# A change to a kernel

A Trainium2 kernel in Tile. Each change is traced through the code before it is run; then its result is given, and at the end why.

## The inputs

From the reference program:

~~~python
D_MODEL = 1024
BATCH = 1
SEQ = 512
DEPTH = 1
GRID_W = 64
CTX_LEN = 256
D_CONV = 1024
CONV_WIDTH = 31
N_HEADS = 8
QK_NOPE = 128
QK_ROPE = 64
V_DIM = 128
Q_LORA = 384
KV_LORA = 256
ROPE_THETA = 10000.0
Q_BLOCK = 128
ATTN_SCALE = (QK_NOPE + QK_ROPE) ** -0.5
D_FF = ((8 * D_MODEL // 3 + 255) // 256) * 256
EPS = 1e-6
_OFF_Q = 2 * D_CONV
_OFF_KV = _OFF_Q + Q_LORA
_OFF_KR = _OFF_KV + KV_LORA
_OFF_GATE = _OFF_KR + QK_ROPE
D_IN = _OFF_GATE + 2 * D_MODEL
kernel_name = "hybrid_conformer_mla_dit_block"
_first_inputs = setup_inputs
_narrow_inputs = setup_inputs
~~~

The reference program's inputs, by name, type and shape:

~~~text
x: float32 [1, 512, 1024]
c: float32 [1, 1024]
ctx: float32 [1, 256, 1024]
c_ctx: float32 [1024]
w_mod: float32 [1, 1024, 6144]
b_mod: float32 [1, 6144]
g_mix: float32 [1, 1024]
g_ffn: float32 [1, 1024]
w_in: float32 [1, 1024, 4800]
g_q: float32 [1, 384]
g_kv: float32 [1, 256]
w_uq: float32 [1, 384, 1536]
w_ukv: float32 [1, 256, 2048]
w_o_mla: float32 [1, 1024, 1024]
w_dw: float32 [1, 31, 1024]
b_dw: float32 [1, 1024]
ln_g: float32 [1, 1024]
ln_b: float32 [1, 1024]
w_pw: float32 [1, 1024, 1024]
w_out: float32 [1, 1024, 1024]
w_13: float32 [1, 1024, 5632]
w_2: float32 [1, 2816, 1024]
g_final: float32 [1024]
~~~

## The kernel

This version passes the check below.

~~~python
import itertools
from contextlib import ExitStack, contextmanager
import numpy as np
import concourse.bass as bass
import concourse.tile as tile
from concourse import mybir
from concourse._compat import with_exitstack
F32 = mybir.dt.float32
F32R = mybir.dt.float32r
AF = mybir.ActivationFunctionType
ALU = mybir.AluOpType
AX = mybir.AxisListType
ET = mybir.EngineType
PSUM = bass.MemoryType.PSUM
P = 128
D = 1024
KD = D // P
S = 512
C = 256
H = 8
TAPS = 31
PAD = TAPS // 2
FF = 2816
KF = FF // P
EPS = 1e-6
TAPS_LATER = 3000
WB = 512
GA = 4
CA = (0, 2, 3, 3, 3, 3, 3, 3)
CB = (6, 5, 5, 5, 5, 5, 5, 8)
G1 = (1, 3, 3, 3, 3, 3, 3, 3)
POOL_LO = (1, 2, 3)
G2 = (6, 5)
NB0 = 2
NB1 = 7
W_BUFS = 6
CQ = 4
CONV1 = 18
LO_P = (1, 1, 0)
WK_AT = (1, 4)
MODS = (3, 3, 3)
MCOLS = (2, 4, 7)
POOL_TAPS = (31, 0, 31, 0, 31, 0, 31, 0)
PE_KC = (2, 2, 2, 2, 2, 2, 2, 2)
WARM = (34, 9, 3)
SCALE = (128 + 64) ** -0.5
VEC = {}
_off = 0
for _n, _w in (("c", 8), ("cc", 8), ("b_mod", 48), ("g_mix", 8), ("g_ffn", 8), ("g_q", 3), ("g_kv", 2),
               ("b_dw", 8), ("ln_g", 8), ("ln_b", 8), ("g_final", 8), ("w_dw", 8 * TAPS)):
    VEC[_n] = (_off, _off + _w)
    _off += _w
NVEC = _off
@with_exitstack
def block_kernel(ctx: ExitStack, tc: tile.TileContext, I, out):
    nc = tc.nc
    pe, act, dve, pool, sp = nc.tensor, nc.scalar, nc.vector, nc.gpsimd, nc.sync
    cp = ctx.enter_context(tc.tile_pool(name="cp", bufs=1))
    wp = ctx.enter_context(tc.tile_pool(name="wp", bufs=3))
    ap = ctx.enter_context(tc.tile_pool(name="ap", bufs=60))
    tp = ctx.enter_context(tc.tile_pool(name="tp", bufs=3))
    sm = ctx.enter_context(tc.tile_pool(name="sm", bufs=4))
    bp = ctx.enter_context(tc.tile_pool(name="bp", bufs=4))
    pp = ctx.enter_context(tc.tile_pool(name="pp", bufs=1, space=PSUM))
    count = [0]
    def nm(s):
        count[0] += 1
        return f"{s}{count[0]}"
    @contextmanager
    def later(offset):
        tc.cur_priority += offset
        yield
        tc.cur_priority -= offset
    def slot(dt=F32, n=512):
        return ap.tile([P, n], dt, tag="act", name=nm("a"))
    def temp(n=512, dt=F32):
        return tp.tile([P, n], dt, tag="tmp", name=nm("t"))
    def small(n, tag="sm"):
        return sm.tile([P, n], F32, tag=f"{tag}{n}", name=nm("s"))
    def pair():
        return (bp.tile([P, 512], F32R, tag="ph", name=nm("ph"), bufs=3),
                bp.tile([P, 512], F32R, tag="pl", name=nm("pl"), bufs=3))
    def split_scaled(src, hi, lo):
        act.activation(hi, src, AF.Copy, scale=SCALE)
        dve.scalar_tensor_tensor(out=lo, in0=src, scalar=SCALE, in1=hi.bitcast(F32), op0=ALU.mult, op1=ALU.subtract)
    def split(src, hi, lo):
        act.copy(hi, src)
        dve.tensor_tensor(out=lo, in0=src, in1=hi.bitcast(F32), op=ALU.subtract)
    def load_w(src, n=1024):
        raw = wp.tile([P, n], F32, tag="wr", name=nm("wr"))
        sp.dma_start(out=raw, in_=src)
        return raw
    def w_slots(n):
        return tuple([wp.tile([P, WB], F32R, tag=t, name=nm(t), bufs=W_BUFS)[:, 0:min(WB, n - a)] for a in range(0, n, WB)]
                     for t in ("wh", "wl"))
    def wc(tiles, o, n=P):
        return tiles[o // WB][:, o % WB:o % WB + n]
    def w_hi(w, raw):
        for i, h in enumerate(w[0]):
            act.copy(h, raw[:, i * WB:i * WB + h.shape[-1]])
    def w_lo(w, raw, eng=None):
        for i, (h, l) in enumerate(zip(*w)):
            (eng or dve).tensor_tensor(out=l, in0=raw[:, i * WB:i * WB + h.shape[-1]], in1=h.bitcast(F32), op=ALU.subtract)
    def split_w(raw, n=1024, eng=None):
        w = w_slots(n)
        w_hi(w, raw)
        w_lo(w, raw, eng)
        return w
    def wtile(src, n=1024):
        return split_w(load_w(src, n), n)
    def mm3(ps, wh, wl, ah, al, first, last):
        pe.matmul(ps, lhsT=wh, rhs=ah, start=first, stop=False)
        pe.matmul(ps, lhsT=wh, rhs=al, start=False, stop=False)
        pe.matmul(ps, lhsT=wl, rhs=ah, start=False, stop=last)
    def gemm(ps, w, acts, sl=slice(None)):
        wh, wl = w
        n = len(acts)
        for k, (ah, al) in enumerate(acts):
            mm3(ps, wc(wh, k * P), wc(wl, k * P), ah[:, sl], al[:, sl], k == 0, k == n - 1)
    vec = cp.tile([P, NVEC], F32, name="vec")
    sp.dma_start(out=vec, in_=I["vec"])
    cst = cp.tile([P, 1152], F32, name="cst")
    ident, cos_t, sin_t = cst[:, 0:128], cst[:, 128:640], cst[:, 640:1152]
    stackr = cp.tile([P, 512], F32R, name="stackr")
    def v(name, i=None, n=1):
        a, b = VEC[name]
        return vec[:, a:b] if i is None else vec[:, a + i:a + i + n]
    ones = cp.tile([P, P], F32, name="ones")
    dve.memset(ones, 1.0)
    mhalf = cp.tile([P, 4], F32, name="mhalf")
    dve.memset(mhalf, -0.5)
    sc = cp.tile([P, 16], F32, name="sc")
    act.activation(sc, vec[:, 0:16], AF.Silu)
    bm1 = cp.tile([P, 16], F32, name="bm1")
    dve.tensor_scalar(out=bm1[:, 0:8], in0=v("b_mod", 8, 8), scalar1=1.0, scalar2=None, op0=ALU.add)
    dve.tensor_scalar(out=bm1[:, 8:16], in0=v("b_mod", 32, 8), scalar1=1.0, scalar2=None, op0=ALU.add)
    wdw = cp.tile([P, KD * TAPS], F32, name="wdw")
    dve.tensor_scalar(out=wdw, in0=v("w_dw"), scalar1=0.5, scalar2=None, op0=ALU.mult)
    modc = cp.tile([P, 32], F32, name="modc")
    def rstd_cols(ps, n, nb):
        var = small(nb, "var")
        dve.tensor_scalar(out=var, in0=ps, scalar1=1.0 / n, scalar2=EPS, op0=ALU.mult, op1=ALU.add)
        r = small(nb, "rst")
        pool.tensor_tensor(out=r, in0=var, in1=mhalf[:, 0:nb], op=ALU.pow)
        return r
    def spread(r, nb, psp):
        dg = temp(nb * P)
        dve.tensor_tensor(
            out=dg.rearrange("p (b j) -> p b j", b=nb),
            in0=ident.unsqueeze(1).to_broadcast([P, nb, P]),
            in1=r.unsqueeze(2).to_broadcast([P, nb, P]), op=ALU.mult)
        bc = psp(nb * P)
        pe.matmul(bc, lhsT=ones, rhs=dg, start=True, stop=True)
        return bc
    def colsum(ps, sq, nb, first, last):
        for b in range(nb):
            pe.matmul(ps[:, b:b + 1], lhsT=sq[:, b * P:(b + 1) * P], rhs=ones[:, 0:1],
                      start=first and b == 0, stop=last and b == nb - 1)
    def ps_x(n=512):
        return pp.tile([P, 512], F32, tag="x", name=nm("px"), bufs=4)[:, 0:n]
    def ps_s():
        return pp.tile([P, 1024], F32, tag="s", name=nm("ps"), bufs=2)
    hx = [(slot(F32R), slot(F32R)) for _ in range(KD)]
    def wide():
        return bp.tile([P, 768], F32, tag="p", name=nm("p"))
    def mod_steps(c, after, acc):
        acc += [slot(), slot()]
        for kc in range(8):
            for e in range(2):
                md = wide()[:, 0:512]
                dve.tensor_copy(out=md[:, 0:1], in_=after[:, 0:1])
                sp.dma_start(out=md, in_=I["w_mod25"][c, kc, :, e * 512:e * 512 + 512])
                if kc:
                    dve.scalar_tensor_tensor(out=acc[e], in0=md, scalar=sc[:, kc:kc + 1], in1=acc[e], op0=ALU.mult, op1=ALU.add)
                else:
                    dve.tensor_scalar(out=acc[e], in0=md, scalar1=sc[:, kc:kc + 1], scalar2=None, op0=ALU.mult)
                yield
    def mod_chunk(c, after):
        acc = []
        pump(mod_steps(c, after, acc), 99)
        return acc
    def mod_cols(c, acc):
        ps = ps_x(8)
        for i in range(8):
            pe.matmul(ps[:, i:i + 1], lhsT=acc[i // 4][:, (i % 4) * P:(i % 4 + 1) * P], rhs=ones[:, 0:1], start=True, stop=True)
        col = modc[:, c * 8:c * 8 + 8]
        dve.tensor_tensor(out=col, in0=ps, in1=bm1[:, 8:16] if c == 2 else v("b_mod", 16 + c * 8, 8), op=ALU.add)
        if c == 0:
            dve.tensor_scalar(out=col, in0=col, scalar1=0.5, scalar2=None, op0=ALU.mult)
        elif c == 2:
            dve.tensor_tensor(out=col, in0=col, in1=v("g_ffn", 0, 8), op=ALU.mult)
    xs, mods, wq, hcs, mcs = [], [], [], [], []
    def load_mod(k):
        t = [slot() for _ in range(4)]
        for j in range(4):
            sp.dma_start(out=t[j], in_=I["w_mod01"][k, :, 2 * j:2 * j + 2, :])
        mods.append(t)
        t = wide()
        sp.dma_start(out=t, in_=I["w_q"][k])
        wq.append(t)
    ab = (ps_s(), ps_s())
    accx = [ab[j // 2][:, (j % 2) * 512:(j % 2) * 512 + 512] for j in range(4)] + [ps_x(), ps_x()]
    tiny = ps_x
    def slab(k, kc):
        return mods[k][kc // 2][:, (kc % 2) * 256:(kc % 2) * 256 + 256]
    gm, sss = [], {}
    def gemv(k, a, b):
        if a == 0:
            gm.append(bp.tile([P, 512], F32, tag="ph", name=nm("gm"), bufs=3)[:, 0:256] if PE_KC[k] < 8 else None)
        for kc in range(a, min(b, 8 - PE_KC[k])):
            if kc == 0:
                dve.tensor_scalar(out=gm[k], in0=slab(k, kc), scalar1=sc[:, kc:kc + 1], scalar2=None, op0=ALU.mult)
            else:
                dve.scalar_tensor_tensor(out=gm[k], in0=slab(k, kc), scalar=sc[:, kc:kc + 1],
                                         in1=gm[k], op0=ALU.mult, op1=ALU.add)
    def mod_sum(k, m=None, n=0):
        ps = tiny(2)
        for j in range(2):
            ops = [(slab(k, kc), sc[:, kc:kc + 1]) for kc in range(8 - n, 8)]
            if m is not None:
                ops.append((m, ones[:, 0:1]))
            for i, (l, r) in enumerate(ops):
                pe.matmul(ps[:, j:j + 1], lhsT=l[:, j * P:(j + 1) * P], rhs=r, start=i == 0, stop=i == len(ops) - 1)
        return ps
    def warm(n):
        ps = tiny(P)
        for _ in range(n):
            pe.matmul(ps, lhsT=ones, rhs=ones, start=True, stop=True)
    def shift_scale(k, ps):
        ss = small(2, "ss")
        dve.tensor_scalar(out=ss[:, 0:1], in0=ps[:, 0:1], scalar1=v("b_mod", k), scalar2=None, op0=ALU.add)
        dve.tensor_scalar(out=ss[:, 1:2], in0=ps[:, 1:2], scalar1=bm1[:, k:k + 1], scalar2=v("g_mix", k),
                          op0=ALU.add, op1=ALU.mult)
        return ss
    def pump(it, n):
        for _ in range(n):
            if next(it, it) is it:
                break
    def ctx_steps():
        for k in range(KD):
            for kc in range(KD):
                act.activation(slab(k, kc), slab(k, kc), AF.Copy, scale=sc[:, 8 + kc:9 + kc])
                if kc == KD - 1:
                    ctx_sum(k)
                yield
    def ctx_sum(k):
        md = mods[k]
        for i, j in ((0, 1), (2, 3), (0, 2)):
            pool.tensor_tensor(out=md[i], in0=md[i], in1=md[j], op=ALU.add)
        if k % 2 == 0:
            mcs.append(slot())
        pool.tensor_tensor(out=mcs[-1][:, k % 2 * 256:k % 2 * 256 + 256], in0=md[0][:, 0:256], in1=md[0][:, 256:512], op=ALU.add)
    kva, qa, kvac, cw = [], [], [], []
    conv, o_t = [None] * KD, [None] * H
    def mm_steps(ps, w, acts):
        wh, wl = w
        n = len(acts)
        for k, (ah, al) in enumerate(acts):
            a_, b_ = wc(wh, k * P), wc(wl, k * P)
            for i, (l, r) in enumerate(((a_, ah), (a_, al), (b_, ah))):
                pe.matmul(ps, lhsT=l, rhs=r, start=k == 0 and i == 0, stop=k == n - 1 and i == 2)
                yield
    def conv_steps(i, wg=None, wa=None):
        u = bp.tile([P, S + 2 * PAD], F32, tag="u", name=nm("u"), bufs=4)
        yield u
        ps = ps_x()
        yield from mm_steps(ps, wg or wtile(I["w_in"][3 + KD + i]), hx)
        sg = temp()
        act.activation(sg, ps, AF.Tanh, scale=0.5)
        ps = ps_x()
        yield from mm_steps(ps, wa or wtile(I["w_in"][3 + i]), hx)
        pool.memset(u[:, 0:PAD], 0.0)
        pool.memset(u[:, PAD + S:], 0.0)
        dve.scalar_tensor_tensor(out=u[:, PAD:PAD + S], in0=sg, scalar=1.0, in1=ps, op0=ALU.add, op1=ALU.mult)
    def conv_taps(i, u):
        a = slot()
        conv[i] = a
        for j in range(TAPS):
            wcol = wdw[:, i * TAPS + j:i * TAPS + j + 1]
            on_pool = j >= TAPS - POOL_TAPS[i]
            if j == 0:
                (pool if on_pool else dve).tensor_scalar(
                    out=a, in0=u[:, 0:S], scalar1=wcol, scalar2=v("b_dw", i), op0=ALU.mult, op1=ALU.add)
            elif on_pool:
                t = bp.tile([P, S], F32, tag="tap", name=nm("tap"), bufs=1)
                pool.tensor_tensor(out=t, in0=u[:, j:j + S], in1=wcol.to_broadcast([P, S]), op=ALU.mult)
                pool.tensor_tensor(out=a, in0=a, in1=t, op=ALU.add)
            else:
                dve.scalar_tensor_tensor(out=a, in0=u[:, j:j + S], scalar=wcol, in1=a, op0=ALU.mult, op1=ALU.add)
    def evac(ps, n=512):
        h, l = slot(F32R), slot(F32R)
        split(ps, h, l)
        return h, l
    vt = {}
    def prep_v(wh, wl, g):
        tiles = []
        for j in range(3):
            ps = ps_x()
            for b in range(2):
                tb = 2 * j + b
                for k in range(2):
                    ah, al = kva[k] if tb < 4 else kvac[k]
                    o = (tb if tb < 4 else tb - 4) * P
                    dst = ps[:, b * 256:(b + 1) * 256]
                    rh, rl = wc(wh, k * 256, 256), wc(wl, k * 256, 256)
                    pe.matmul(dst, lhsT=ah[:, o:o + P], rhs=rh, start=k == 0, stop=False)
                    pe.matmul(dst, lhsT=ah[:, o:o + P], rhs=rl, start=False, stop=False)
                    pe.matmul(dst, lhsT=al[:, o:o + P], rhs=rh, start=False, stop=k == 1)
            tiles.append(evac(ps))
        vt[g] = tiles
    kt = {}
    def prep_kx(wh, wl, base):
        ps = ps_x()
        for k in range(2):
            o = base + k * P
            mm3(ps, wc(wh, o), wc(wl, o), kva[k][0], kva[k][1], k == 0, k == 1)
        return evac(ps)
    def prep_kc(wh, wl, base, h, kx):
        ps = ps_x(C)
        for k in range(2):
            o = base + k * P
            mm3(ps, wc(wh, o), wc(wl, o), kvac[k][0], kvac[k][1], k == 0, k == 1)
        kc = slot(F32R)
        split(ps, kc[:, 0:C], kc[:, C:2 * C])
        kt[h] = (kx, (kc[:, 0:C], kc[:, C:2 * C]))
    qn, qs = {}, {}
    def prep_qn(wh, wl, h):
        ps = ps_x()
        for k in range(3):
            mm3(ps, wc(wh, k * P), wc(wl, k * P), qa[k][0], qa[k][1], k == 0, k == 2)
        qn[h] = slot(F32R), slot(F32R)
        split_scaled(ps, *qn[h])
    def prep_qr(wh, wl):
        ps = ps_x()
        for k in range(3):
            o = 384 + k * P
            mm3(ps, wc(wh, o), wc(wl, o), qa[k][0], qa[k][1], k == 0, k == 2)
        return rope_split(rope_ts(ps))
    def rope_ts(ps):
        ts = []
        for tab in (cos_t, sin_t):
            t = temp()
            dve.tensor_tensor(out=t, in0=ps, in1=tab, op=ALU.mult)
            ts.append(t)
        return ts
    def rope_split(ts):
        o = []
        for t in ts:
            o.append(pair())
            split(t, *o[-1])
        return o
    def rope_sum(ps, terms, e):
        for i, hl in enumerate(terms):
            o = (2 * e + i) * P
            for j, x in enumerate(hl):
                pe.matmul(ps, lhsT=stackr[:, o:o + P], rhs=x, start=i + j == 0, stop=i + j == 2)
    def stack_q(h, terms):
        ps = ps_x()
        rope_sum(ps, terms, h % 2)
        t = slot(F32R)
        act.activation(t, ps, AF.Copy, scale=SCALE)
        dve.scalar_tensor_tensor(out=t[64:128, :], in0=ps[64:128, :], scalar=SCALE, in1=t[64:128, :].bitcast(F32),
                                 op0=ALU.mult, op1=ALU.subtract)
        qs[h] = t
    def prep(h):
        o = h % 2 * D
        n = 640 if o else D
        w = wtile(I["w_uq"][h // 2, :, o:o + n], n)
        if o:
            prep_qn(*w, h)
            kx = prep_kx(*w, n - 256)
            prep_kc(*w, n - 256, h, kx)
            return
        terms = prep_qr(*w)
        prep_qn(*w, h)
        kx = prep_kx(*w, n - 256)
        prep_kc(*w, n - 256, h, kx)
        stack_q(h, terms)
        prep_v(*wtile(I["w_uv"][h // 2], 512), h // 2)
        stack_q(h + 1, terms)
    def scores(h, qb):
        qh, ql = qn[h]
        (kxh, kxl), (kch, kcl) = kt[h]
        s = ps_s()
        q0 = qb * P
        for i, (l, rx_, rc_) in enumerate((
                (qh, kxh, kch), (qh, kxl, kcl), (ql, kxh, kch),
                (qs[h], krh, krc[:, 0:C]), (qs[h], krl, krc[:, C:2 * C]))):
            pe.matmul(s[:, 0:512], lhsT=l[:, q0:q0 + P], rhs=rx_, start=i == 0, stop=i == 4)
            pe.matmul(s[:, 512:768], lhsT=l[:, q0:q0 + P], rhs=rc_, start=i == 0, stop=i == 4)
        nmx = small(1, "nmx")
        dve.reduce_max(nmx, s[:, 0:768], axis=AX.X, negate=True)
        p = wide()
        den = small(1, "den")
        act.activation(p, s[:, 0:768], AF.Exp, bias=nmx, accum_out=den)
        r = small(1, "r")
        dve.reciprocal(r, den)
        act.activation(p, p, AF.Copy, scale=r)
        return p
    def attend(h, ps_):
        g, e = h // 2, h % 2
        po = ps_x()
        for kb in range(6):
            pt = ps_x()
            for qb in range(4):
                pe.transpose(pt[:, qb * P:(qb + 1) * P], ps_[qb][:, kb * P:(kb + 1) * P], ident)
            ph, pl = pair()
            split(pt, ph, pl)
            vh, vl = vt[g][kb // 2]
            o = (kb % 2) * 256 + e * P
            mm3(po, vh[:, o:o + P], vl[:, o:o + P], ph, pl, kb == 0, kb == 5)
        a = slot()
        act.copy(a, po)
        o_t[h] = a
    def gate_w(i, after=None):
        raw = wp.tile([P, D], F32, tag="wr", name=nm("wr"))
        if after is not None:
            act.copy(raw[:, 0:1], after[:, 0:1])
        sp.dma_start(out=raw, in_=I["w_in"][i])
        return split_w(raw)
    def gate(i, after=None, w=None):
        w = w or gate_w(i, after)
        ps = ps_x()
        gemm(ps, w, hx)
        t = slot()
        act.activation(t, ps, AF.Tanh, scale=0.5)
        return t
    sg_mla = [None] * KD
    def gate_mla(i, after=None, w=None):
        sg_mla[i] = gate(19 + KD + i, after, w)
    with tc.manual_schedule(engines={ET.PE, ET.DVE, ET.Activation, ET.Pool, ET.SP}):
        for k in range(KD):
            t = slot()
            sp.dma_start(out=t, in_=I["xT"][:, k, :])
            xs.append(t)
        load_mod(0)
        sp.dma_start(out=ident, in_=I["cst"][:, 0:128])
        load_mod(1)
        load_mod(2)
        load_mod(3)
        ssq = slot()
        for k in range(KD):
            sq = ssq if k == 0 else temp()
            act.activation(sq, xs[k], AF.Square)
            if k:
                dve.tensor_tensor(out=ssq, in0=ssq, in1=sq, op=ALU.add)
        warm(WARM[0])
        st = tiny(4)
        colsum(st, ssq, 4, True, True)
        warm(WARM[1])
        w = w_slots(768)
        w_hi(w, wq[0])
        gemv(0, 0, GA)
        r = rstd_cols(st, D, 4)
        w_lo(w, wq[0], pool)
        gemv(0, GA, 8)
        ps = mod_sum(0, gm[0], PE_KC[0])
        bc = spread(r, 4, tiny)
        warm(WARM[2])
        rx = slot()
        ctx_it = ctx_steps()
        for k in range(KD):
            nxt = k + 1 < KD
            if k + 4 < KD:
                load_mod(k + 4)
            if k == 1:
                cs = [slot() for _ in range(4)]
                for j in range(4):
                    sp.dma_start(out=cs[j], in_=I["ctxT"][:, j, :])
                ctxs = [cs[i // 2][:, (i % 2) * C:(i % 2) * C + C] for i in range(KD)]
            if k == 3:
                sp.dma_start(out=cst[:, 128:1152], in_=I["cst"][:, 128:1152])
                mats = slot()
                sp.dma_start(out=mats, in_=I["cst"][:, 1152:1664])
            if k == 4:
                load_c = [load_w(I["w_in"][3 + o]) for o in (KD, 0, KD + 1, 1)]
            pump(ctx_it, CA[k])
            if nxt:
                gemv(k + 1, 0, G1[k])
            ss = shift_scale(k, ps)
            if nxt:
                gemv(k + 1, G1[k], 3)
            hh, hl = hx[k]
            t = temp()
            dve.scalar_tensor_tensor(out=t, in0=xs[k], scalar=ss[:, 1:2], in1=rx if k else bc, op0=ALU.mult, op1=ALU.mult)
            act.activation(hh, t, AF.Identity, bias=ss[:, 0:1])
            if k == 0:
                act.copy(rx, bc)
            if nxt:
                w2 = w_slots(768)
                w_hi(w2, wq[k + 1])
                gemv(k + 1, 3, G2[k > 0])
            dve.scalar_tensor_tensor(out=hl, in0=t, scalar=ss[:, 0:1], in1=hh.bitcast(F32), op0=ALU.add, op1=ALU.subtract)
            if nxt:
                gemv(k + 1, G2[k > 0], 8)
            if nxt:
                w_lo(w2, wq[k + 1], pool if k + 1 in POOL_LO else dve)
            if k >= KD - 2:
                cw.append(split_w(load_c[k - KD + 2]))
            pump(ctx_it, CB[k])
            for j in range(6):
                pe.matmul(accx[j], lhsT=wc(w[0], j * P), rhs=hh, start=k == 0, stop=False)
            if nxt:
                ps = mod_sum(k + 1, gm[k + 1], PE_KC[k + 1])
            for j in range(6):
                pe.matmul(accx[j], lhsT=wc(w[1], j * P), rhs=hh, start=False, stop=False)
            for j in range(6):
                pe.matmul(accx[j], lhsT=wc(w[0], j * P), rhs=hl, start=False, stop=k == KD - 1)
            if nxt:
                w = w2
        def squares(srcs, n):
            o = []
            for p_ in srcs:
                sq = slot(n=n)
                act.activation(sq, p_, AF.Square)
                o.append(sq)
            return o
        def added(o):
            for sq in o[1:]:
                dve.tensor_tensor(out=o[0], in0=o[0], in1=sq, op=ALU.add)
            return o[0]
        def diag(r, n):
            dg = slot(n=n)
            dve.tensor_tensor(
                out=dg.rearrange("p (b j) -> p b j", b=n // P),
                in0=ident.unsqueeze(1).to_broadcast([P, n // P, P]),
                in1=r.unsqueeze(2).to_broadcast([P, n // P, P]), op=ALU.mult)
            return dg
        def bcast(dg, n):
            bc = tiny(n)
            pe.matmul(bc, lhsT=ones, rhs=dg, start=True, stop=True)
            o = slot(n=n)
            act.copy(o, bc)
            return o
        def latent_t(srcs, g, bc, dst, n):
            ts = []
            for i, s_ in enumerate(srcs):
                t = slot(n=n)
                dve.scalar_tensor_tensor(out=t, in0=s_, scalar=v(g, i), in1=bc, op0=ALU.mult, op1=ALU.mult)
                act.copy(dst[i][0], t)
                ts.append(t)
            return ts
        def latent_lo(ts, dst):
            for i, t in enumerate(ts):
                dve.tensor_tensor(out=dst[i][1], in0=t, in1=dst[i][0].bitcast(F32), op=ALU.subtract)
        for n_, lst in ((2, kva), (3, qa)):
            for _ in range(n_):
                lst.append((slot(F32R), slot(F32R)))
        krh, krl = slot(F32R), slot(F32R)
        krc = slot(F32R)
        for _ in range(2):
            h_ = slot(F32R)
            kvac.append((h_[:, 0:C], h_[:, C:2 * C]))
        def ctx_mods(a, b):
            for k in range(a, b):
                m = mcs[k // 2][:, k % 2 * 256:k % 2 * 256 + 256]
                for j in range(2):
                    pe.matmul(pm[:, j * 8 + k:j * 8 + k + 1], lhsT=m[:, j * P:(j + 1) * P], rhs=ones[:, 0:1], start=True, stop=True)
        misc = tiny()
        st_kv, st_q, st_c, st_c2, pm = misc[:, 0:4], misc[:, 4:8], misc[:, 8:10], misc[:, 10:12], misc[:, 16:32]
        steps = conv_steps(0, cw[0], cw[1])
        u0 = next(steps)
        pump(steps, 5)
        kq = squares(accx[2:4], S)
        qq = squares([accx[5], accx[0], accx[1]], S)
        q2 = slot()
        act.copy(q2, accx[5])
        colsum(st_kv, added(kq), 4, True, True)
        r_kv = rstd_cols(st_kv, 256, 4)
        qs_ = added(qq)
        tk = rope_ts(accx[4])
        dg_kv = diag(r_kv, S)
        tk = rope_split(tk)
        act.copy(stackr, mats)
        cw += [w_slots(D)]
        w_hi(cw[2], load_c[2])
        cq = squares(ctxs[:CQ], C)
        pump(steps, 6)
        colsum(st_q, qs_, 4, True, True)
        r_q = rstd_cols(st_q, 384, 4)
        pump(steps, 6)
        bc_kv = bcast(dg_kv, S)
        cq += squares(ctxs[CQ:], C)
        for sq in cq[1:]:
            pool.tensor_tensor(out=cq[0], in0=cq[0], in1=sq, op=ALU.add)
        dg_q = diag(r_q, S)
        rope_sum(accx[4], tk, 0)
        act.copy(krh, accx[4])
        dve.tensor_tensor(out=krl, in0=accx[4], in1=krh.bitcast(F32), op=ALU.subtract)
        pump(steps, 5)
        w_lo(cw[2], load_c[2])
        latent_lo(latent_t(accx[2:4], "g_kv", bc_kv, kva, S), kva)
        bc_q = bcast(dg_q, S)
        for k in range(0, KD, 2):
            ctx_mods(k, k + 2)
            pump(steps, 3)
        load_w8 = [load_w(I["w_in"][1]), load_w(I["w_in"][2]), load_w(I["w_uq"][0, :, 0:D]), load_w(I["w_in"][0]),
                   load_w(I["w_uv"][0], 512)]
        tq = latent_t([accx[0], accx[1], q2], "g_q", bc_q, qa, S)
        pump(steps, 2)
        colsum(st_c, cq[0], 2, True, True)
        r_c = rstd_cols(st_c, D, 2)
        ssc = small(16, "ssc")
        dve.tensor_tensor(out=ssc[:, 0:8], in0=pm[:, 0:8], in1=v("b_mod", 0, 8), op=ALU.add)
        dve.tensor_tensor(out=ssc[:, 8:16], in0=pm[:, 8:16], in1=bm1[:, 0:8], op=ALU.add)
        dve.tensor_tensor(out=ssc[:, 8:16], in0=ssc[:, 8:16], in1=v("g_mix", 0, 8), op=ALU.mult)
        dg_c = diag(r_c, C)
        latent_lo(tq, qa)
        cw += [split_w(load_c[3], D, pool if LO_P[0] else dve)]
        pump(steps, 10)
        rc = bcast(dg_c, C)
        pump(steps, 99)
        steps = conv_steps(1, cw[2], cw[3])
        u1 = next(steps)
        pump(steps, 24)
        ts, wk = [], []
        for k in range(KD + 1):
            if k < KD:
                t = temp(C)
                dve.scalar_tensor_tensor(out=t, in0=ctxs[k], scalar=ssc[:, 8 + k:9 + k], in1=rc, op0=ALU.mult, op1=ALU.mult)
                hc = slot(F32R)
                hcs.append((hc[:, 0:C], hc[:, C:2 * C]))
                act.activation(hcs[k][0], t, AF.Identity, bias=ssc[:, k:k + 1])
                ts.append(t)
            if k:
                dve.scalar_tensor_tensor(out=hcs[k - 1][1], in0=ts[k - 1], scalar=ssc[:, k - 1:k], in1=hcs[k - 1][0].bitcast(F32),
                                         op0=ALU.add, op1=ALU.subtract)
            if k in WK_AT:
                wk.append(split_w(load_w8[len(wk)], D, pool if LO_P[1 + len(wk)] else dve))
        pump(steps, CONV1)
        pkv = ps_x()
        for j in range(2):
            gemm(pkv[:, j * C:(j + 1) * C], wk[j], hcs)
        wu = split_w(load_w8[2])
        kq = squares([pkv[:, 0:C], pkv[:, C:2 * C]], C)
        pump(steps, 5)
        colsum(st_c2, added(kq), 2, True, True)
        r_c2 = rstd_cols(st_c2, 256, 2)
        wkr = split_w(load_w8[3])
        dg_c = diag(r_c2, C)
        pump(steps, 99)
        terms = prep_qr(*wu)
        prep_qn(*wu, 0)
        bc_c = bcast(dg_c, C)
        pkr = ps_x(C)
        gemm(pkr, wkr, hcs)
        latent_lo(latent_t([pkv[:, 0:C], pkv[:, C:2 * C]], "g_kv", bc_c, kvac, C), kvac)
        wv = split_w(load_w8[4], 512)
        split(pkr, krc[:, 0:C], krc[:, C:2 * C])
        stack_q(0, terms)
        kx = prep_kx(*wu, 768)
        stack_q(1, terms)
        prep_kc(*wu, 768, 0, kx)
        prep_v(*wv, 0)
    with later(TAPS_LATER):
        conv_taps(0, u0)
        conv_taps(1, u1)
    for h in range(H):
        pr = [scores(h, qb) for qb in range(2)]
        if h < 6:
            it = conv_steps(h + 2)
            u = next(it)
            pump(it, 24)
        pr += [scores(h, qb) for qb in range(2, 4)]
        if h < 6:
            pump(it, 99)
            with later(TAPS_LATER):
                conv_taps(h + 2, u)
        if h + 1 < H:
            prep(h + 1)
        if h == 6:
            gate_mla(0, o_t[4])
        if h == 7:
            gate_mla(1, o_t[5])
            gate_mla(2, o_t[5])
        attend(h, pr)
    for i in range(3, KD):
        gate_mla(i, o_t[6])
    if True:
        maccs = [[], [], []]
        mods_it = itertools.chain(*(mod_steps(i, o_t[7], maccs[i]) for i in range(3)))
        tot = slot()
        for i in range(1, KD):
            dve.tensor_tensor(out=tot, in0=conv[0] if i == 1 else tot, in1=conv[i], op=ALU.add)
        sg_conv = [gate(19 + i, o_t[6]) for i in range(2)]
        mean = ps_x()
        pe.matmul(mean, lhsT=ones, rhs=tot, start=True, stop=True)
        ssq = slot()
        for i in range(KD):
            dve.scalar_tensor_tensor(out=conv[i], in0=mean, scalar=-1.0 / D, in1=conv[i], op0=ALU.mult, op1=ALU.add)
            sq = temp() if i else ssq
            act.activation(sq, conv[i], AF.Square)
            if i:
                dve.tensor_tensor(out=ssq, in0=ssq, in1=sq, op=ALU.add)
        for i in range(2, 7):
            sg_conv.append(gate(19 + i, o_t[6]))
            pump(mods_it, MODS[0])
        st = ps_x(4)
        colsum(st, ssq, 4, True, True)
        sg_conv.append(gate(19 + 7, o_t[6]))
        oa = []
        for h in range(H):
            a, b = slot(F32R), slot(F32R)
            split(o_t[h], a, b)
            oa.append((a, b))
        bc = spread(rstd_cols(st, D, 4), 4, ps_x)
        yc = []
        for i in range(KD):
            dve.tensor_tensor(out=conv[i], in0=conv[i], in1=bc, op=ALU.mult)
            t = temp()
            act.activation(t, conv[i], AF.Silu, bias=v("ln_b", i), scale=v("ln_g", i))
            a, b = slot(F32R), slot(F32R)
            split(t, a, b)
            yc.append((a, b))
        m1 = []
        for i in range(KD):
            w = wtile(I["w_o"][i])
            ps = ps_x()
            gemm(ps, w, oa)
            dve.scalar_tensor_tensor(out=sg_mla[i], in0=sg_mla[i], scalar=1.0, in1=ps, op0=ALU.add, op1=ALU.mult)
            m1.append(sg_mla[i])
            pump(mods_it, MODS[1])
        mg = []
        for i in range(KD):
            w = wtile(I["w_pw"][i])
            ps = ps_x()
            gemm(ps, w, yc)
            t = sg_conv[i]
            dve.scalar_tensor_tensor(out=t, in0=t, scalar=1.0, in1=ps, op0=ALU.add, op1=ALU.mult)
            dve.tensor_tensor(out=t, in0=t, in1=m1[i], op=ALU.add)
            a, b = slot(F32R), slot(F32R)
            split(t, a, b)
            mg.append((a, b))
            pump(mods_it, MODS[2])
            if i in MCOLS:
                mod_cols(MCOLS.index(i), maccs[MCOLS.index(i)])
        HALF = (slice(0, 256), slice(256, 512))
        x2 = []
        sq2 = slot()
        ssqs = [sq2[:, 0:256], sq2[:, 256:512]]
        def out_tile(i, ps, sl, hf):
            dve.scalar_tensor_tensor(out=x2[i][:, sl], in0=ps, scalar=modc[:, i:i + 1], in1=x2[i][:, sl], op0=ALU.mult, op1=ALU.add)
            for q in hf:
                sq = temp(256)
                act.activation(sq, x2[i][:, HALF[q]], AF.Square)
                if i == 0:
                    dve.tensor_copy(out=ssqs[q], in_=sq)
                else:
                    dve.tensor_tensor(out=ssqs[q], in0=ssqs[q], in1=sq, op=ALU.add)
        for i in range(KD):
            t = slot() if i < 5 else bp.tile([P, S + 2 * PAD], F32, tag="u", name=nm("x2"), bufs=4)[:, 0:S]
            act.copy(t[:, 0:1], m1[0][:, 0:1])
            sp.dma_start(out=t, in_=I["xT"][:, i, :])
            x2.append(t)
        for i in range(5):
            ps = ps_x()
            gemm(ps, wtile(I["w_out"][i]), mg)
            out_tile(i, ps, slice(0, 512), (0, 1))
        wo = {i: wtile(I["w_out"][i]) for i in (5, 6, 7)}
        hx2 = [(slot(F32R), slot(F32R)) for _ in range(KD)]
        gt = []
        def glu(pa, pb):
            a = temp()
            act.activation(a, pa, AF.Silu)
            t = temp()
            dve.tensor_tensor(out=t, in0=pb, in1=a, op=ALU.mult)
            h, l = pair() if len(gt) >= KF - 3 else (slot(F32R), slot(F32R))
            split(t, h, l)
            gt.append((h, l))
        def half(i, q, hooks={}):
            ps = ps_x(256)
            wh, wl = wo[i]
            for k in range(KD):
                if k in hooks:
                    hooks[k]()
                mm3(ps, wc(wh, k * P), wc(wl, k * P), mg[k][0][:, HALF[q]], mg[k][1][:, HALF[q]], k == 0, k == KD - 1)
            return ps
        def half_out(i, q, ps):
            sl = HALF[q]
            dve.scalar_tensor_tensor(out=x2[i][:, sl], in0=ps, scalar=modc[:, i:i + 1], in1=x2[i][:, sl], op0=ALU.mult, op1=ALU.add)
            sq = temp(256)
            act.activation(sq, x2[i][:, sl], AF.Square)
            if i < 7:
                dve.tensor_tensor(out=ssqs[q], in0=ssqs[q], in1=sq, op=ALU.add)
            return sq
        st, bcs, dgs, sq7 = [None, None], [None, None], [None, None], [None, None]
        def n_part(q):
            st[q] = ps_x(2)
            colsum(st[q], ssqs[q], 2, True, False)
        def n_sum(q):
            colsum(st[q], sq7[q], 2, False, True)
        def n_diag(q, r):
            dgs[q] = temp(256)
            dve.tensor_tensor(
                out=dgs[q].rearrange("p (b j) -> p b j", b=2),
                in0=ident.unsqueeze(1).to_broadcast([P, 2, P]),
                in1=r.unsqueeze(2).to_broadcast([P, 2, P]), op=ALU.mult)
        def n_bcast(q):
            bcs[q] = ps_x(256)
            pe.matmul(bcs[q], lhsT=ones, rhs=dgs[q], start=True, stop=True)
        pend = []
        def n_lo():
            if pend:
                q, k, t = pend.pop()
                hh, hl = hx2[k]
                dve.scalar_tensor_tensor(out=hl[:, HALF[q]], in0=t, scalar=modc[:, 8 + k:9 + k], in1=hh[:, HALF[q]].bitcast(F32),
                                         op0=ALU.add, op1=ALU.subtract)
        def n_hx(q, *ks):
            sl = HALF[q]
            for k in ks:
                t = temp(256)
                dve.scalar_tensor_tensor(out=t, in0=x2[k][:, sl], scalar=modc[:, 16 + k:17 + k], in1=bcs[q], op0=ALU.mult, op1=ALU.mult)
                act.activation(hx2[k][0][:, sl], t, AF.Identity, bias=modc[:, 8 + k:9 + k])
                n_lo()
                pend.append((q, k, t))
        def mm_half(ps, w, k, q):
            mm3(ps[:, HALF[q]], wc(w[0], k * P), wc(w[1], k * P), hx2[k][0][:, HALF[q]], hx2[k][1][:, HALF[q]], k == 0, k == KD - 1)
        raw = [load_w(I["w_13"][j]) for j in (0, KF, 1)]
        w13 = [w_slots(D) for _ in range(3)]
        with tc.manual_schedule(engines={ET.PE, ET.DVE, ET.Activation, ET.Pool}):
            half_out(5, 0, half(5, 0))
            half_out(6, 0, half(6, 0))
            ps = half(7, 0, {6: lambda: n_part(0)})
            sq7[0] = half_out(7, 0, ps)
            ps = half(5, 1, {4: lambda: n_sum(0)})
            r = rstd_cols(st[0], D, 2)
            n_diag(0, r)
            half_out(5, 1, ps)
            w_hi(w13[0], raw[0])
            w_lo(w13[0], raw[0], pool)
            ps = half(6, 1, {NB0: lambda: n_bcast(0)})
            n_hx(0, 0, 1)
            half_out(6, 1, ps)
            w_hi(w13[1], raw[1])
            w_lo(w13[1], raw[1], pool)
            n_hx(0, 2, 3)
            ps = half(7, 1, {6: lambda: n_part(1)})
            sq7[1] = half_out(7, 1, ps)
            n_hx(0, 4, 5)
            pa = ps_s()
            pb = ps_s()
            for k in range(KD):
                if k == 4:
                    n_sum(1)
                    r = rstd_cols(st[1], D, 2)
                    w_hi(w13[2], raw[2])
                    w_lo(w13[2], raw[2], pool)
                    n_hx(0, 6, 7)
                    n_diag(1, r)
                    n_lo()
                if k == NB1:
                    n_bcast(1)
                for j in range(2):
                    mm_half(pa[:, j * 512:j * 512 + 512], w13[j], k, 0)
            n_hx(1, *range(KD))
            n_lo()
            for k in range(KD):
                mm_half(pb, w13[2], k, 0)
            for k in range(KD):
                for j in range(2):
                    mm_half(pa[:, j * 512:j * 512 + 512], w13[j], k, 1)
            for k in range(KD):
                mm_half(pb, w13[2], k, 1)
        glu(pa[:, 0:512], pa[:, 512:1024])
        gemm(pb[:, 512:1024], wtile(I["w_13"][KF + 1]), hx2)
        glu(pb[:, 0:512], pb[:, 512:1024])
        for j in range(2, KF):
            ps = ps_s()
            pab = [ps[:, 0:512], ps[:, 512:1024]]
            for e, o in enumerate((j, KF + j)):
                w = wtile(I["w_13"][o])
                gemm(pab[e], w, hx2)
            glu(*pab)
            if j == 4:
                macc = mod_chunk(3, x2[0])
            if j == 14:
                mod_cols(3, macc)
        sq2 = slot()
        ssqs = [sq2[:, 0:256], sq2[:, 256:512]]
        PARTS = ((0, 8), (8, 16), (16, 22))
        def ff_tile(i, ps, sl, hf):
            dve.scalar_tensor_tensor(out=x2[i][:, sl], in0=ps, scalar=modc[:, 24 + i:25 + i], in1=x2[i][:, sl], op0=ALU.mult, op1=ALU.add)
            for q in hf:
                sq = temp(256)
                act.activation(sq, x2[i][:, HALF[q]], AF.Square)
                if i == 0:
                    dve.tensor_copy(out=ssqs[q], in_=sq)
                else:
                    dve.tensor_tensor(out=ssqs[q], in0=ssqs[q], in1=sq, op=ALU.add)
        def w_2(i):
            return [wtile(I["w_2"][i, :, a * P:b * P], (b - a) * P) for a, b in PARTS]
        def w2_gemm(ps, ws, sl, hooks={}):
            for (a, b), (wh, wl) in zip(PARTS, ws):
                for k in range(a, b):
                    if k in hooks:
                        hooks[k]()
                    o = (k - a) * P
                    mm3(ps, wc(wh, o), wc(wl, o), gt[k][0][:, sl], gt[k][1][:, sl], k == 0, k == KF - 1)
        for i in range(KD - 1):
            ps = ps_x()
            w2_gemm(ps, w_2(i), slice(0, 512))
            ff_tile(i, ps, slice(0, 512), (0, 1))
        ws = w_2(KD - 1)
        i = KD - 1
        st, dg, xg = [None, None], [None, None], [slot() for _ in range(KD)]
        def f_part(q):
            st[q] = ps_x(2)
            colsum(st[q], ssqs[q], 2, True, False)
        def f_sum(q, sq):
            colsum(st[q], sq, 2, False, True)
            r = rstd_cols(st[q], D, 2)
            dg[q] = temp(256)
            dve.tensor_tensor(
                out=dg[q].rearrange("p (b j) -> p b j", b=2),
                in0=ident.unsqueeze(1).to_broadcast([P, 2, P]),
                in1=r.unsqueeze(2).to_broadcast([P, 2, P]), op=ALU.mult)
        def f_out(q):
            sl = HALF[q]
            bc = ps_x(256)
            pe.matmul(bc, lhsT=ones, rhs=dg[q], start=True, stop=True)
            for k in range(0, KD, 2):
                t = slot()
                for e in range(2):
                    dve.tensor_tensor(out=t[:, HALF[e]], in0=xg[k + e][:, sl], in1=bc, op=ALU.mult)
                if k < KD - 2:
                    sp.dma_start(out=out[k:k + 2, :, sl].rearrange("k p s -> p k s"), in_=t.rearrange("p (k s) -> p k s", k=2))
                else:
                    for e in range(2):
                        sp.dma_start(out=out[k + e, :, sl], in_=t[:, HALF[e]])
        def f_tile(ps, q):
            sl = HALF[q]
            dve.scalar_tensor_tensor(out=x2[i][:, sl], in0=ps, scalar=modc[:, 24 + i:25 + i], in1=x2[i][:, sl], op0=ALU.mult, op1=ALU.add)
            sq = temp(256)
            act.activation(sq, x2[i][:, sl], AF.Square)
            act.activation(xg[i][:, sl], x2[i][:, sl], AF.Copy, scale=v("g_final", i))
            return sq
        with tc.manual_schedule(engines={ET.PE, ET.DVE, ET.Activation, ET.Pool}):
            ps = ps_x(256)
            w2_gemm(ps, ws, HALF[0])
            sq = f_tile(ps, 0)
            for k in range(KD - 1):
                act.activation(xg[k], x2[k], AF.Copy, scale=v("g_final", k))
            ps = ps_x(256)
            w2_gemm(ps, ws, HALF[1], {1: lambda: f_part(0), 4: lambda: f_sum(0, sq), 11: lambda: f_out(0), 18: lambda: f_part(1)})
            f_sum(1, f_tile(ps, 1))
            f_out(1)
def _rope_consts():
    f32 = np.float32
    t = np.arange(S)
    inv = (f32(10000.0) ** (-np.arange(0, 32, 2, dtype=f32) / f32(32))).astype(f32)
    tab = np.zeros((P, 1664), f32)
    for r in range(P):
        pos = (t // 64 if r % 64 < 32 else t % 64).astype(f32)
        ang = (pos * inv[r % 16]).astype(f32)
        tab[r, 128:640] = np.cos(ang)
        tab[r, 640:1152] = np.sin(ang) if r % 32 < 16 else -np.sin(ang)
    tab[:, 0:128] = np.eye(P, dtype=f32)
    i = np.arange(P)
    for e in range(2):
        src = 64 * e + i % 64
        for j, row in enumerate((src, src ^ 16)):
            tab[row, 1152 + (2 * e + j) * P + i] = 1.0
    return tab
def _cols(a):
    a = np.asarray(a).reshape(-1, P)
    return a.T
def _tiles(w):
    k, n = w.shape
    return np.ascontiguousarray(w.reshape(k // P, P, n // P, P).transpose(2, 1, 0, 3)).reshape(n // P, P, k)
def _layout(i):
    i = {n: np.asarray(a) for n, a in i.items()}
    w_in = i["w_in"][0]
    a, g, q, kv, kr, gc, gm = np.split(w_in, [1024, 2048, 2432, 2688, 2752, 3776], axis=1)
    w_q = np.concatenate([q[:, :256], kv, kr, kr, q[:, 256:]], axis=1)
    uq = i["w_uq"][0].reshape(3, P, 4, 2, 192)
    ukv = i["w_ukv"][0].reshape(2, P, H, 2, P)
    qn = uq[..., :P].transpose(3, 2, 1, 0, 4).reshape(2, 4, P, 384)
    qr = uq[..., P:].transpose(2, 1, 0, 3, 4).reshape(4, P, 384)
    uk = ukv[:, :, :, 0].transpose(2, 1, 0, 3).reshape(4, 2, P, 256)
    mod = i["w_mod"][0].reshape(KD, P, 6, KD, P)
    o = {
        "xT": i["x"][0].T.reshape(KD, P, S).transpose(1, 0, 2),
        "ctxT": i["ctx"][0].T.reshape(4, 2, P, C).transpose(2, 0, 1, 3).reshape(P, 4, 2 * C),
        "cst": _rope_consts(),
        "vec": np.concatenate([
            _cols(i["c"]), _cols(i["c_ctx"]), _cols(i["b_mod"]), _cols(i["g_mix"]), _cols(i["g_ffn"]),
            _cols(i["g_q"]), _cols(i["g_kv"]), _cols(i["b_dw"]), _cols(i["ln_g"]), _cols(i["ln_b"]),
            _cols(i["g_final"]),
            i["w_dw"][0].reshape(TAPS, KD, P).transpose(2, 1, 0).reshape(P, KD * TAPS)], axis=1),
        "w_mod01": mod[:, :, 0:2].transpose(3, 1, 0, 2, 4).reshape(KD, P, KD, 256),
        "w_mod25": mod[:, :, 2:6].transpose(2, 0, 1, 3, 4).reshape(4, KD, P, D),
        "w_q": w_q.reshape(KD, P, 768),
        "w_in": _tiles(np.concatenate([kr, kr, kv, a, g, gc, gm], axis=1)),
        "w_uq": np.concatenate([qn[0], qr, uk[:, 0], qn[1], uk[:, 1]], axis=2),
        "w_uv": ukv[:, :, :, 1].reshape(2, P, 4, 256).transpose(2, 1, 0, 3).reshape(4, P, 512),
        "w_o": _tiles(i["w_o_mla"][0]),
        "w_pw": _tiles(i["w_pw"][0]),
        "w_out": _tiles(i["w_out"][0]),
        "w_13": _tiles(i["w_13"][0]),
        "w_2": _tiles(i["w_2"][0]),
    }
    return {n: np.ascontiguousarray(x) for n, x in o.items()}
SHAPES = {
    "xT": (P, KD, S), "ctxT": (P, 4, 2 * C), "cst": (P, 1664), "vec": (P, NVEC),
    "w_mod01": (KD, P, KD, 256), "w_mod25": (4, KD, P, D), "w_q": (KD, P, 768), "w_in": (35, P, D),
    "w_uq": (4, P, 1664), "w_uv": (4, P, 512), "w_o": (KD, P, D), "w_pw": (KD, P, D), "w_out": (KD, P, D),
    "w_13": (2 * KF, P, D), "w_2": (KD, P, FF),
}
def program():
    import concourse.bacc as bacc
    nc = bacc.Bacc("TRN2", target_bir_lowering=False, num_devices=1)
    ins = {n: nc.dram_tensor(f"in_{n}_dram", s, F32, kind="ExternalInput").ap() for n, s in SHAPES.items()}
    out = nc.dram_tensor("out_0_dram", (KD, P, S), F32, kind="ExternalOutput").ap()
    with tile.TileContext(nc) as tc:
        block_kernel(tc, ins, out)
    return nc
def kernel(**inputs):
    from concourse.bass_utils import run_bass_kernel_spmd
    arrays = {f"in_{n}_dram": a for n, a in _layout(inputs).items()}
    r = run_bass_kernel_spmd(program(), [arrays], core_ids=[0])
    got = r.results[0]["out_0_dram"]
    return np.ascontiguousarray(got.reshape(D, S).T).reshape(1, S, D)
~~~

## The check

Each version is built for the chip and then run in the instruction-level simulator with its race detector on. The run must end, and the outputs must be finite and agree with the reference within bounds. A version can fail by a data race, a semaphore race, a deadlock, NaN or inf, wrong values, a read of memory that it has not written, or a refusal by the build. The simulator fills memory that was never written with NaN and refuses most reads of bytes that still belong to an earlier tile. Tile gives a tile its slot at its first write; tiles of one tag take their slots in the order in which the code first writes them, while other ready work may be reordered; a deadlock over slots is found when the kernel is built.

## Change 1, to the kernel above

~~~diff
--- before.py
+++ after.py
@@ -57,7 +57,7 @@
     pe, act, dve, pool, sp = nc.tensor, nc.scalar, nc.vector, nc.gpsimd, nc.sync
     cp = ctx.enter_context(tc.tile_pool(name="cp", bufs=1))
     wp = ctx.enter_context(tc.tile_pool(name="wp", bufs=3))
-    ap = ctx.enter_context(tc.tile_pool(name="ap", bufs=60))
+    ap = ctx.enter_context(tc.tile_pool(name="ap", bufs=59))
     tp = ctx.enter_context(tc.tile_pool(name="tp", bufs=3))
     sm = ctx.enter_context(tc.tile_pool(name="sm", bufs=4))
     bp = ctx.enter_context(tc.tile_pool(name="bp", bufs=4))
~~~

### Trace

1. Hunk 1, the only one: pool `ap` goes from `bufs=60` to `bufs=59`. It touches tag `"act"`, which every `slot()` uses, 2 KiB per partition per slot. No shape, index, PSUM bank, engine or semaphore line changes.

2. Space. SBUF use falls by 2048 bytes per partition, so no refusal for space follows. A reused slot is released only after all accessors of the earlier tile, so fewer slots add waits and no unordered access. The open question: does some first write of an "act" tile need a 60th slot whose release depends on that write?

3. Opening loop. `xs` 8, `ssq` 1, `load_mod(0..3)` 16, `rx` 1: 26, with `ssq` gone after `colsum`. Each trip adds 2 `hx` and up to 4 `mods`, frees `xs[k]`; `cs` 4, `mats` 1, `mcs` 4. `mods[k]` frees at `ctx_sum(k)`: pumped steps CA+CB run 6, 13, 21, 29, 37, so mods[0] frees in k=1, mods[1] in k=2, mods[2] in k=3. At k=3: xs 5, rx 1, mods 3..7 plus mods[2] 24, hx 8, cs 4, mats 1, mcs 2 = 45. Below 59.

4. Latent section. hx 16, cs 4, mcs 4, `kq` 2, `qq` 3, `q2`, `cq` 8, diags and `bc_*` about 4, kva 4, qa 6, krh/krl 2, `latent_t` temporaries 3. Even summed with no release this is 57, and `kq`, `qq`, `cq[1:]` die early. Later `hcs` 8 replaces `cs`, `mcs`. It fits.

5. Attention loop. Standing tiles: hx 16, kva 4, qa 6, krh, krl, krc 3, kvac 2 = 31. At trip h, `prep(h + 1)` precedes `attend(h, pr)`; qn[h], kt[h], qs[h] are last read in `scores`, which come before.
h=1: conv[0..3] 4, o_t[0] 1, vt[0] 6 (read by attend(1)), qn 2, kx 2, kc 1, qs 2, vt[1] 6, then o_t[1] 1: 31+25 = 56.
h=3: conv 6, o_t 3, vt 12, head set 7: 31+28 = 59, then `a = slot()` for o_t[3].
h=5: conv[0..7] 8, o_t[0..4] 5, vt[2] 6, vt[3] 6, head set 7: 31+32 = 63 in program order.

6. 63 exceeds the passing 60, so the program-order count is not the true need. This loop is outside `manual_schedule`, and work may be reordered, but same-tag tiles are first written in code order: conv[7], qn[6], kx, kc, qs[6], vt[3] (6), qs[7], o_t[5]. What can be released before each?
`act.copy(a, po)` writes o_t[5] after the last `mm3(po, vh...)`, so vt[2] is fully read by then. The attend(5) matmuls use `pair()` and `ps_x()`, not "act", so they could run before prep(6) finishes, but `ps_x` (tag "x") and `pair()` (tags "ph", "pl") also follow code order. The `ps_x` tiles of attend(5) come after those of `stack_q(7)`.

7. Follow tag "x", 4 slots. Code order in prep(6): qr, qn, kx, kc, stack_q(6), v0, v1, v2, stack_q(7), then `po`, `pt` ×6. attend needs `po` plus at least one rotating `pt`: 2 slots. So two of v1, v2, stack_q(7) can stay in PSUM unevacuated while attend(5) completes and frees vt[2]. `pair()`: `terms` holds 2 of 3, read by `rope_sum` matmuls of stack_q(7), which need only a PSUM slot. With "act" order, v2 (2 tiles) and qs[7] (1) can be deferred: 63−3 = 60.

8. Further releases at that point. qa is read by prep(7) `prep_qn`; kva and kvac by `prep_kx`, `prep_kc` of head 7; krh, krl, krc by scores(6), scores(7); hx by the gates. conv tiles live until the layer norm, o_t until `split(o_t[h], a, b)`. qn[5], kt[5] are already excluded. vt[2] has three pairs, `vt[g][kb // 2]`: vt[2][0] frees after kb=1 of attend(5), which still needs `po` and `pt`. To start attend, at most two "x" tiles of prep may be pending, so v1 must be evacuated. Recount then: 31 + conv 8 + o_t 5 + vt[2] 6 + qn 2 + kx 2 + kc 1 + qs[6] 1 + vt[3][0..1] 4 = 60.

9. Can three be pending? With v1, v2 and stack_q(7) held, one "x" slot remains; `po` is called first, yet first written after `pt` kb=0, which is freed by `split` into a pair. Code write order is pt0, po, pt1. pt0 passes, `po` takes the last slot, pt1 has none. vt[2][0] is read again at kb=1, which needs pt1. Nothing frees; the cycle closes at 59. conv[7] cannot be deferred, its first write precedes qn[6] in tag order.

10. Tail, briefly. At `oa`: hx free after the last gate, sg 16, conv 8, o_t/oa 16, maccs up to 6, yc 16 replacing conv: near the limit too, but later. In the FFN: x2 5, hx2 16, gt 38 = 59, with `macc` 2 freed at j=14; `sq2` follows once hx2 dies. That fits 59 exactly.

11. Weighing. The minimum need at prep(6)/attend(5) counts to 60, equal to the passing value, and 59 leaves the `evac` of v1 waiting on vt[2], which waits on a PSUM slot held behind that `evac`. Expected: a slot deadlock found at build.

Verdict before the run: it deadlocks (chance of passing: 7 in 100).

### Result

The version deadlocked.

~~~text
DeadlockException: Deadlock detected!
Tile a895_3712 (needed by I-3714, InstTensorTensor from kernel.py::88) is waiting for a slot of tag 'act' of pool 'ap' (bufs=59); all of that tag's slots are held by a10_101, a11_102, a12_103, a13_104, a14_105, a15_106, a16_107, a171_809, a172_810, a173_811, a174_812, a175_813, a176_814, a177_815, a178_816, a179_817, a180_818, a181_819, a182_820, a183_821, a184_822, a185_823, a1_92, a2_93, a322_1402, a353_1494, a388_1678, a3_94, a451_1888, a486_2042, a4_95, a542_2287, a577_2441, a5_96, a640_2651, a675_2805, a6_97, a702_2931, a703_2932, a705_2948, a706_2949, a708_2965, a709_2966, a731_3050, a76 [cut]
Tile px905_3753 (needed by I-3754, InstMatmult from kernel.py::406) is waiting for a slot of tag 'x' of pool 'pp' (bufs=4); all of that tag's slots are held by px893_3698, px896_3715, px899_3732, px901_3740.
Tile p923_3828 (needed by I-3830, InstActivation from kernel.py::395) is waiting for a slot of tag 'p' of pool 'bp' (bufs=4); all of that tag's slots are held by p832_3429, p837_3448, p849_3503, p854_3522.
Tile ps931_3853 (needed by I-3854, InstMatmult from kernel.py::389) is waiting for a slot of tag 's' of pool 'pp' (bufs=2); all of that tag's slots are held by ps921_3815, ps926_3834.
If the tiles on a line above must be live at the same time, raise bufs= for their tag or give some of them another tag.
  line 1020, in kernel: r = run_bass_kernel_spmd(program(), [arrays], core_ids=[0])
  line 1014, in program: with tile.TileContext(nc) as tc:
~~~

## Trying a fix

Step 11 found it, closing the cycle of step 9: `a895_3712` is the low half of v1's `evac`, `px893_3698` its unevacuated PSUM tile, `px901_3740` `po`, and `px905_3753` the second `pt`. The holder list is cut. A repair must run `attend(5)` before `prep(6)` takes slots.

~~~diff
--- before.py
+++ after.py
@@ -667,4 +667,6 @@
             with later(TAPS_LATER):
                 conv_taps(h + 2, u)
+        if h == 5:
+            attend(h, pr)
         if h + 1 < H:
             prep(h + 1)
@@ -674,5 +676,6 @@
             gate_mla(1, o_t[5])
             gate_mla(2, o_t[5])
-        attend(h, pr)
+        if h != 5:
+            attend(h, pr)
     for i in range(3, KD):
         gate_mla(i, o_t[6])
~~~

At h=5, 31 standing, 8 conv, 5 o_t and 6 vt[2] tiles plus o_t[5] make 51 once the head set is read. After vt[2] dies, prep(6) reaches 31+8+6+7+6 = 58. Head 3 peaks at 59 before `attend(3)` releases vt[1]. The main remaining risk is the FFN, where x2 5, hx2 16 and gt 38 make exactly 59, with no spare slot. No tile, bank or arithmetic changes, so values should hold. Chance of passing: 88 in 100.

The patched version passed the check.

The pass confirms that 59 slots suffice once `attend(5)` precedes `prep(6)`, through the FFN too; the patched version was not run on a chip. The patch cures the cycle and keeps all of the change, but gives up the early code-order place of `prep(6)`. The first try's "must run `attend(5)` before `prep(6)` takes slots" is too strong: moving only `prep_v` and `stack_q(7)` behind `attend(5)` leaves 56 live before `o_t[5]` and 57 with it, by count, untested.

## Why change 1 failed

The rule comes from the check's statement: tiles of one tag are first written in code order, and a cycle of slot waits stops the build. Two tags close one here when the next "act" release needs a PSUM "x" slot, while the "x" slots are held by tiles whose evacuation needs "act". Before the change, the 60th slot let the v1 tile be evacuated, and its PSUM slot went to the second `pt`.

On a chip. The build stops while the instructions are being ordered, so no program exists and nothing reaches a chip.

The trace in hindsight. Steps 8 and 9 decided it and hold. Step 4 is false in "Even summed with no release this is 57": `mats` adds 1, the diags with `bc_kv`, `bc_q`, `rc` are 6 rather than 4, and `latent_t` temporaries are 5 rather than 3, giving 62. That section fits only through releases. Step 10's "near the limit too" was not counted for the part before the FFN; the patched version passed with `bufs=59`, so the tail holds no second shortage.

To carry over. When `bufs` of a widely shared tag is cut, count the live tiles at the busiest first write in tag order, and check whether the next release needs a slot of another tag, such as PSUM "x", whose holders wait on the first tag. Moving the reader that frees slots ahead of the writer that needs them can lower the peak without restoring a slot.
